# A change to a kernel

A Trainium2 kernel in Tile for eight cores. Each change is traced through the code before it is run; then its result is given, and at the end why.

## The inputs

From the reference program:

~~~python
D_MODEL = 1024
BATCH = 1
SEQ = 512
DEPTH = 1
N_MEM = 256
XATTN_HEADS = 4
XATTN_HEAD_DIM = D_MODEL // XATTN_HEADS
D_FF = 2816
GLA_HEADS = 4
GLA_DK = 64
GLA_DV = 128
GLA_KEY_W = GLA_HEADS * GLA_DK
GLA_VAL_W = GLA_HEADS * GLA_DV
GATE_RANK = 16
GATE_TAU = 16.0
CHUNK = 64
CONV_W = 512
CONV_K = 3
D_MIX = GLA_VAL_W + CONV_W
EPS = 1e-6
IN_SPLITS = (GLA_KEY_W, GLA_KEY_W, GLA_VAL_W, GLA_VAL_W, GATE_RANK, GATE_RANK,
             CONV_W, CONV_W, CONV_W)
D_IN = sum(IN_SPLITS)
kernel_name = "hybrid_gla_shortconv_macaron_memxattn"
_drawn_inputs = setup_float32
def setup_float32(seed: int = 0) -> dict:
    key = jax.random.key(0)
    ks = iter(jax.random.split(key, 40))
    def dense(shape, fan_in):
        return jax.random.normal(next(ks), shape, jnp.float32) * (fan_in ** -0.5)
    def gain(shape):
        return 1.0 + 0.02 * jax.random.normal(next(ks), shape, jnp.float32)
    def small(shape, scale=0.02, offset=0.0):
        return offset + scale * jax.random.normal(next(ks), shape, jnp.float32)
    L = DEPTH
    return {
        "x": jax.random.normal(next(ks), (BATCH, SEQ, D_MODEL), jnp.float32),
        "mem": jax.random.normal(next(ks), (BATCH, N_MEM, D_MODEL), jnp.float32),
        "ffn1_norm": gain((L, D_MODEL)),
        "ffn1_w_gate": dense((L, D_MODEL, D_FF), D_MODEL),
        "ffn1_w_up": dense((L, D_MODEL, D_FF), D_MODEL),
        "ffn1_w_down": dense((L, D_FF, D_MODEL), D_FF),
        "mix_norm": gain((L, D_MODEL)),
        "w_in": dense((L, D_MODEL, D_IN), D_MODEL),
        "gate_fwd_w": dense((L, GATE_RANK, GLA_KEY_W), GATE_RANK),
        "gate_fwd_b": small((L, GLA_KEY_W), 0.5, 1.0),
        "gate_bwd_w": dense((L, GATE_RANK, GLA_KEY_W), GATE_RANK),
        "gate_bwd_b": small((L, GLA_KEY_W), 0.5, 1.0),
        "gla_norm": gain((L, GLA_VAL_W)),
        "conv_w": dense((L, CONV_K, CONV_W), CONV_K),
        "conv_b": small((L, CONV_W)),
        "w_out": dense((L, D_MIX, D_MODEL), D_MIX),
        "xattn_norm": gain((L, D_MODEL)),
        "mem_norm": gain((L, D_MODEL)),
        "xattn_w_q": dense((L, D_MODEL, D_MODEL), D_MODEL),
        "xattn_w_kv": dense((L, D_MODEL, 2 * D_MODEL), D_MODEL),
        "xattn_w_o": dense((L, D_MODEL, D_MODEL), D_MODEL),
        "ffn2_norm": gain((L, D_MODEL)),
        "ffn2_w_gate": dense((L, D_MODEL, D_FF), D_MODEL),
        "ffn2_w_up": dense((L, D_MODEL, D_FF), D_MODEL),
        "ffn2_w_down": dense((L, D_FF, D_MODEL), D_FF),
        "final_norm": gain((D_MODEL,)),
    }
def setup_float32(seed=0):
    import zlib
    import numpy as np
    out = dict(_drawn_inputs(seed))
    spreads = {}
    factors = {'ffn1_norm': 4.826,
     'gate_bwd_w': 2.696,
     'gla_norm': 8.0,
     'conv_b': 5.562,
     'xattn_norm': 8.0,
     'mem_norm': 8.0,
     'ffn2_norm': 8.0,
     'final_norm': 2.805}
    for name, (base, spread) in spreads.items():
        noise = np.random.default_rng([zlib.crc32(name.encode()), seed]).standard_normal(out[name].shape)
        drawn = base * np.exp(spread * noise) if base else spread * noise
        out[name] = __import__('jax').numpy.asarray(drawn.astype(out[name].dtype))
    for name, factor in factors.items():
        out[name] = (out[name] * factor).astype(out[name].dtype)
    return out
def setup_inputs():
    return {k: jnp.asarray(v).astype(jnp.bfloat16) for k, v in setup_float32(0).items()}
~~~

## The kernel

This version passes the check below. Parts that the changes do not touch are left out, as marked.

~~~python
import concourse.bass as bass
import concourse.masks as masks
from concourse import mybir
BF = mybir.dt.bfloat16
F32 = mybir.dt.float32
HF = mybir.dt.float16
AF = mybir.ActivationFunctionType
OP = mybir.AluOpType
GROUP = [list(range(8))]
EPS = 1e-6
XS = 1.0 / 16
NB, BT = 2, 256
FT = [(0, 128), (128, 128), (256, 96)]
def input_shard_spec():
    a = ("core_a", "core_b", "hbm")
    h = ("core_a", "core_b")
    return {
        "ffn1_w_gate": (None, None, a), "ffn1_w_up": (None, None, a), "ffn1_w_down": (None, None, a),
        "ffn2_w_gate": (None, None, a), "ffn2_w_up": (None, None, a), "ffn2_w_down": (None, None, a),
        "mix_norm": (None, a), "xattn_norm": (None, a), "ffn2_norm": (None, a), "final_norm": (a,),
        "gate_fwd_w": (None, None, h), "gate_bwd_w": (None, None, h),
        "gate_fwd_b": (None, h), "gate_bwd_b": (None, h),
        "gla_norm": (None, a), "conv_w": (None, None, a), "conv_b": (None, a),
        "w_out": (None, None, a), "xattn_w_q": (None, None, h), "xattn_w_o": (None, h, None),
    }
def kernel(tc, ins, outs):
    nc = tc.nc
    ET = mybir.EngineType
    with (
        tc.sbuf_pool(name="w", bufs=1) as wp,
        tc.sbuf_pool(name="t", bufs=2) as tp,
        tc.psum_pool(name="pa", bufs=6) as pa,
        tc.psum_pool(name="pb", bufs=2) as pb,
    ):
        with tc.manual_schedule(engines={ET.PE, ET.DVE, ET.Activation, ET.Pool, ET.SP}):
            _body(tc, nc, ins, outs, wp, tp, pa, pb)
def _body(tc, nc, ins, outs, wp, tp, pa, pb):
    V, S, P, G, Q = nc.vector, nc.scalar, nc.tensor, nc.gpsimd, nc.sync
    mm = P.matmul
    def W(shape, dt, name, tag=None, bufs=None):
        return wp.tile(shape, dt, name=name, tag=tag or name, bufs=bufs)
    def PA(name="pa"):
        return pa.tile([128, 512], F32, name=name, tag="pa")
    def PB(name="pb"):
        return pb.tile([128, 512], F32, name=name, tag="pb")
    def PBh(name="pbh"):
        return pb.tile([128, 1024], HF, name=name, tag="pb")
    def PAb(name="pab"):
        return pa.tile([128, 1024], BF, name=name, tag="pa")
    def PBb(name="pbb"):
        return pb.tile([128, 1024], BF, name=name, tag="pb")
# ... lines 52 to 58 left out
    S.dma_start(out=rows8[:], in_=ins["ffn1_norm"][0].rearrange("(k p) -> k p", p=128))
    S.preload_act_table_set("natural_log_exp_and_others")
    xn = [W([128, 2, 2, 512], BF, f"xn{b}") for b in range(NB)]
    xsrc = ins["x"][0].rearrange("(t p) d -> p t d", p=128)
    wgu = [[W([128, 8, 352], BF, f"w{c}0", f"w{c}") for c in "gu"]]
    wdn = [W([128, 24, 128], BF, "wdn0", "wdn")]
    def ld_gu(i, k):
        for c in range(2):
            ld_g(i, c, k)
    def ld_g(i, c, k):
        src = ins[f"ffn{i + 1}_w_{'up' if c else 'gate'}"][0].rearrange("(k p) n -> p k n", p=128)
        Q.dma_start(out=wgu[i][c][:, k:k + 4, :], in_=src[:, k:k + 4, :])
    def ld_dn(i):
        src = ins[f"ffn{i + 1}_w_down"][0].rearrange("(r q) n -> q r n", q=352)
        s01 = src[0:256].rearrange("(p f) r n -> p r f n", f=2)
        Q.dma_start(out=wdn[i][:, 0:16, :].rearrange("p (r f) n -> p r f n", f=2), in_=s01)
        Q.dma_start(out=wdn[i][0:96, 16:24, :], in_=src[256:352, :, :])
    for h in range(2):
        Q.dma_start(out=xn[0][:, h, :, :], in_=xsrc[:, 0:2, h * 512:(h + 1) * 512])
# ... lines 78 to 92 left out
    def ld(dst, off, n):
        Q.dma_start(out=wi[:, :, dst:dst + n], in_=win[:, :, bass.ds(off, n)])
# ... lines 95 to 105 left out
    def pool_vectors():
        for i, nm in ((16, "mix_norm"), (17, "xattn_norm"), (18, "ffn2_norm")):
            G.dma_start(out=rows[i:i + 1, :], in_=ins[nm][:, :])
        G.dma_start(out=rows[19:20, :], in_=ins["final_norm"].rearrange("(a b) -> a b", a=1))
        G.dma_start(out=rows[21:22, 0:64], in_=ins["gla_norm"][:, :])
        G.dma_start(out=rows[21:22, 64:128], in_=ins["conv_b"][:, :])
    def mix_loads():
        V.memset(wi[0:1, 0, 128:129], 0.0)
        ld(128, hd * 64, 64)
        ld(192, 2592 + pid * 64, 64)
        ld(0, 1024 + pid * 64, 64)
        ld(64, 2080 + pid * 64, 64)
# ... lines 118 to 121 left out
    def late_loads():
        V.memset(wkv[0:1, 0, 0:1], 0.0)
        kvs = ins["xattn_w_kv"][0].rearrange("(k p) n -> p k n", p=128)
        Q.dma_start(out=wkv[:, :, 0:256], in_=kvs[:, :, bass.ds(hd * 256, 256)])
        Q.dma_start(out=wkv[:, :, 256:512], in_=kvs[:, :, bass.ds(1024 + hd * 256, 256)])
    def later_loads():
        for i in range(2):
            Q.dma_start(out=wout[64 * i:64 * i + 64, :, :],
                        in_=ins["w_out"][0, 512 * i:512 * i + 512, :].rearrange("(r p) n -> p r n", p=64))
        Q.dma_start(out=wq[:], in_=ins["xattn_w_q"][0].rearrange("(k p) n -> p k n", p=128))
        Q.dma_start(out=wo[:], in_=ins["xattn_w_o"][0].rearrange("(c p) n -> p c n", p=128))
    pidp = P.partition_id()
    jp = pidp % 2
    jv = V.partition_id() % 2
    ones = W([128, 128], BF, "ones")
    V.memset(ones[:], 1.0)
    mhalf = W([128, 2], F32, "mhalf")
    V.memset(mhalf[:], -0.5)
    quarter = W([8, 1], BF, "quarter")
    V.memset(quarter[:], XS * XS / 1024)
    onesh = W([128, 128], HF, "onesh")
    V.memset(onesh[:], 1.0)
    eps = W([128, 1], F32, "eps")
    V.memset(eps[:], EPS)
    epsx = W([128, 1], F32, "epsx")
    V.memset(epsx[:], EPS * XS * XS)
    c40 = W([128, 1], F32, "c40")
    V.memset(c40[:], 40.0)
    leig = W([128, 1], F32, "leig")
    V.memset(leig[:], -2.0794415416798357)
    ident = W([128, 128], HF, "ident")
    V.tensor_copy(ident[:], identb[:])
    carry = W([128, BT], F32, "carry")
    G.memset(carry[:], 1.0)
    G.memset(carry[:].rearrange("p (c t) -> p c t", t=64)[:, :, 0:1], 0.0)
    msk = W([128, 2, 128], BF, "msk")
    G.memset(msk[:], 1.0)
    G.affine_select(out=msk[:, 0, :], in_=msk[:, 0, :], compare_op=OP.is_ge, fill=0.0, base=0,
                    pattern=[[1, 128]], channel_multiplier=-1)
    G.affine_select(out=msk[:, 1, :], in_=msk[:, 1, :], compare_op=OP.is_ge, fill=0.0, base=0,
                    pattern=[[-1, 128]], channel_multiplier=1)
    G.memset(msk[0:64, 0, 64:128], 0.0)
    G.memset(msk[64:128, 1, 0:64], 0.0)
    g8 = W([128, 8], F32, "g8")
    gc = W([128, 32], F32, "gc")
    g8m = W([128, 8], F32, "g8m")
    gx = W([128, 4], F32, "gx")
    gx0 = W([128, 1], F32, "gx0")
    g3h = W([128, 1], F32, "g3h")
    xg3 = [W([128, BT], F32, f"xg3{b}") for b in range(NB)]
    def columns_first():
        ps = PBb()
        P.transpose(ps[:, 0:8], rows8[:], identb[0:8, 0:8])
        V.tensor_scalar(out=g8[:], in0=ps[:, 0:8], scalar1=XS, scalar2=None, op0=OP.mult)
    def columns_rest():
        ps = PBb()
        P.transpose(ps[:, 0:32], rows[:, :], identb[0:32, 0:32])
        V.tensor_copy(gc[:], ps[:, 0:32])
        V.tensor_scalar(out=gx[:], in0=gc[:, 16:20], scalar1=XS, scalar2=None, op0=OP.mult)
        V.tensor_scalar(out=gx0[:], in0=gc[:, 16:17], scalar1=0.5, scalar2=None, op0=OP.mult)
        V.tensor_scalar(out=g3h[:], in0=gc[:, 19:20], scalar1=0.5, scalar2=None, op0=OP.mult)
        V.tensor_scalar(out=g8m[:], in0=gc[:, 8:16], scalar1=XS, scalar2=None, op0=OP.mult)
    actg = [[W([m, 8, BT], HF, f"actg{f}{b}") for f, (o, m) in enumerate(FT)] for b in range(NB)]
    mixg = [W([128, 8, BT], HF, f"mixg{b}") for b in range(NB)]
    every = [[W([128, 8, BT], HF, f"ev{s}{b}") for b in range(NB)] for s in range(2)]
    ev8 = [[W([8, BT], BF, f"evq{s}{b}") for b in range(NB)] for s in range(2)]
    every += every
    ev8 += ev8
    evl = [[every[1][b][:].rearrange("p r f -> p (r f)")[:, t * 1024:(t + 1) * 1024].rearrange("p (r f) -> p r f", r=8)
            for t in range(2)] for b in range(NB)]
    evql = [[W([8, 128], BF, f"evql{b}{t}") for t in range(2)] for b in range(NB)]
    vwog = W([128, 8, 128], HF, "vwog")
    flat = lambda ll: [t[:] for l in ll for t in l]
    xT = [W([128, 8, BT], HF, f"xT{b}") for b in range(NB)]
    memT = W([128, 8, 256], HF, "memT")
    xres = [[W([128, BT], F32, f"xres{s}{b}", f"xres{b}", 2) for b in range(NB)] for s in range(4)]
    bc = {}
    col = {}
    def turn(src, h, ps):
        for k in range(4):
            for i in range(2):
                P.transpose(ps[:, (2 * k + i) * 128:(2 * k + i + 1) * 128], src[:, h, i, k * 128:(k + 1) * 128], identb[:])
        return ps
    def turned(ps, dst, g, h, act=False):
        if act:
            for k in range(4):
                S.activation(out=dst[:, 4 * h + k, :], in_=ps[:, k * BT:(k + 1) * BT], func=AF.Copy, scale=g[:, 4 * h + k:4 * h + k + 1])
            return
        V.tensor_tensor(out=dst[:, 4 * h:4 * h + 4, :], in0=ps[:].rearrange("p (k t) -> p k t", k=4),
                        in1=g[:, 4 * h:4 * h + 4].unsqueeze(2).to_broadcast([128, 4, BT]), op=OP.mult)
    def row_sums(src, t, ss):
        junk = tp.tile([128, 2, 512], BF, name="junk", tag="junk", bufs=1)
        S.activation(out=junk[:], in_=src[:, :, t, :], func=AF.Square, accum_out=ss[:, t % 2:t % 2 + 1])
    def rstd16(key, ss):
        l = tp.tile([128, 2], F32, name="ssl")
        S.activation(out=l[:], in_=ss[:], func=AF.Ln, scale=XS * XS / 1024, bias=epsx[:])
        c = W([128, 2], F32, f"col{key}")
        S.activation(out=c[:], in_=l[:], func=AF.Exp, scale=-0.5)
        col[key] = c
        return c
    dgs = {}
    def diag(key):
        dg = dgs[key] = tp.tile([128, 2, 128], HF, name="dg")
        for t in range(2):
            V.tensor_scalar(out=dg[:, t, :], in0=ident[:], scalar1=col[key][:, t:t + 1], scalar2=None, op0=OP.mult)
    def col_to_rows(key, name=None):
        ps = PB("bcx")
        mm(ps[:, 0:BT], onesh[:], dgs[key][:].rearrange("p a b -> p (a b)"), start=True, stop=True)
        bc[key] = W([128, BT], F32, f"bc{key}") if name is None else W([128, BT], F32, name[0], name[1], bufs=name[2])
        S.copy(bc[key][:], ps[:, 0:BT])
    def residual_T():
        ps = PBb("res")
        off = (pidp // 4) * 1024 + (pidp % 4) * 128
        for b in range(NB):
            for t in range(2):
                P.transpose(ps[:, (2 * b + t) * 128:(2 * b + t + 1) * 128], xn[b][:].rearrange("p h t d -> p (h t d)")[:, bass.ds(off + t * 512, 128)], identb[:])
        return ps
    with tc.collective(
        replica_groups=GROUP, sems=26,
        shared_outs=flat(actg) + [t[:] for t in mixg] + flat(every[0:2]) + flat(ev8[0:2]) + flat(evql) + [vwog[:]],
    ) as cc:
        nsem = [0]
        def send(dst, src, repeat, group=None):
            if group is None:
                group = [1]
            if len(group) == 1:
                group += [cc.sems[nsem[0]], 0]
                nsem[0] += 1
            group[2] += cc.remote_dma_broadcast_einops(dst, src, remote_sem=group[1], repeat=repeat)
            group.append(dst)
            if len(group) == 3 + group[0]:
                cc.wait_inc(group[1], group[2], acquire=group[3:])
        def gu_mm(i, rhs, f, c, ps, ks):
            o, m = FT[f]
            for k in ks:
                mm(ps[:m, 0:BT], wgu[i][c][:, k, f:256:2] if f < 2 else wgu[i][c][:, k, 256:352], rhs[:, k, :], start=k == 0, stop=k == 7)
        def gu_sil(f, pg, r):
            o, m = FT[f]
            gs = tp.tile([128, BT], F32, name="gs")
            V.tensor_tensor(out=gs[:m], in0=pg[:m, 0:BT], in1=r[:m, :], op=OP.mult)
            sil = tp.tile([128, BT], HF, name="sil")
            S.activation(out=sil[:m], in_=gs[:m], func=AF.Silu)
            return sil
        def gu_fin(b, f, sil, pu, group):
            o, m = FT[f]
            act = tp.tile([128, BT], HF, name="act", bufs=4)
            V.scalar_tensor_tensor(out=act[:m], in0=pu[:m, 0:BT], scalar=XS, in1=sil[:m], op0=OP.mult, op1=OP.mult)
            send(actg[b][f][:], act[:m], "R p f -> S p R f", group)
        def gu_act(b, f, pg, pu, r, group):
            gu_fin(b, f, gu_sil(f, pg, r), pu, group)
        def gu(i, b, rhs, r, groups, fs=range(3)):
            for f in fs:
                pg, pu = PA("pg"), PA("pu")
                gu_mm(i, rhs, f, 0, pg, range(8))
                gu_mm(i, rhs, f, 1, pu, range(8))
                gu_act(b, f, pg, pu, r, groups[f])
        def down_mm(i, b, ps, fs=range(3), c0=0, c1=BT, Rs=range(8)):
            for f in fs:
                o, m = FT[f]
                for R in Rs:
                    mm(ps[:, c0:c1], wdn[i][:m, 2 * R + f if f < 2 else 16 + R, :], actg[b][f][:, R, c0:c1],
                       start=f == 0 and R == 0, stop=f == 2 and R == 7)
            return ps
        xg = {}
        def gained(s, b):
            t = xg[(s, b)] = tp.tile([128, BT], F32, name="xg", bufs=2)
            V.tensor_scalar(out=t[:], in0=xres[s][b][:], scalar1=gx[:, s:s + 1], scalar2=None, op0=OP.mult)
        def update(s, b, ps, scale, r, mid=None, late=False):
            y = ps[:, 0:BT]
            if r is not None:
                t = tp.tile([128, BT], F32, name="ybc")
                V.tensor_tensor(out=t[:], in0=y, in1=r[:], op=OP.mult)
                y = t[:]
            pay = tp.tile([128, BT], HF, name="pay")
            V.scalar_tensor_tensor(out=pay[:], in0=y, scalar=gx[:, s:s + 1] if scale == 1.0 else gx0[:], in1=xg[(s, b)][:], op0=OP.mult, op1=OP.add)
            pair = [2] if s == 0 or s == 2 and b == 0 else None
            send(every[s][b][:], pay[:], "R p f -> S p R f", pair)
            xnew = xres[s + 1][b]
            V.scalar_tensor_tensor(out=xnew[:], in0=y, scalar=scale, in1=xres[s][b][:], op0=OP.mult, op1=OP.add)
            sq = tp.tile([128, BT], BF, name="sq")
            if late:
                mid()
            S.activation(out=sq[:], in_=xnew[:], func=AF.Square)
            if mid is not None and not late:
                mid()
            pq = PB("ssq")
            mm(pq[0:1, 0:BT], ones[:, 0:1], sq[:], start=True, stop=True)
            sqr = tp.tile([1, BT], BF, name="sqr")
            V.tensor_copy(sqr[:], pq[0:1, 0:BT])
            send(ev8[s][b][:], sqr[:], "R p f -> S (R p) f", pair)
        def last(b, t, ps, r, mids, end):
            sl = slice(t * 128, t * 128 + 128)
            y = tp.tile([128, 128], F32, name="ybc", tag="ybcl")
            V.tensor_tensor(out=y[:], in0=ps[:, sl], in1=r[:, sl], op=OP.mult)
            xgo = tp.tile([128, 128], HF, name="xgo")
            xnew = tp.tile([128, 128], F32, name="xlast")
            def pre():
                V.scalar_tensor_tensor(out=xgo[:], in0=y[:], scalar=g3h[:], in1=xg3[b][:, sl], op0=OP.mult, op1=OP.add)
            if not end:
                pre()
            V.scalar_tensor_tensor(out=xnew[:], in0=y[:], scalar=0.5 / XS, in1=xres[3][b][:, sl], op0=OP.mult, op1=OP.add)
            if end:
                pre()
            sq = tp.tile([128, 128], BF, name="sql")
            S.activation(out=sq[:], in_=xnew[:], func=AF.Square)
            if end:
                pq = PB("ssq")
                mm(pq[0:1, 0:128], ones[:, 0:1], sq[:], start=True, stop=True)
                sqr = tp.tile([1, 128], BF, name="sqrl")
                V.tensor_copy(sqr[:], pq[0:1, 0:128])
                send(evql[b][t][:], sqr[:], "R p f -> S (R p) f")
                pt = PBh()
                P.transpose(pt[:, 0:128], xgo[:], ident[:])
                pay = tp.tile([128, 128], HF, name="payl")
                V.tensor_copy(pay[:], pt[:, 0:128])
                send(evl[b][t][:], pay[:], "R p f -> S p R f")
                for m in mids:
                    m()
                return
            mids[0]()
            pt = PBh()
            P.transpose(pt[:, 0:128], xgo[:], ident[:])
            pay = tp.tile([128, 128], HF, name="payl")
            V.tensor_copy(pay[:], pt[:, 0:128])
            pair = [2]
            send(evl[b][t][:], pay[:], "R p f -> S p R f", pair)
            mids[1]()
            pq = PB("ssq")
            mm(pq[0:1, 0:128], ones[:, 0:1], sq[:], start=True, stop=True)
            sqr = tp.tile([1, 128], BF, name="sqrl")
            V.tensor_copy(sqr[:], pq[0:1, 0:128])
            send(evql[b][t][:], sqr[:], "R p f -> S (R p) f", pair)
            mids[2]()
        fc = {}
        def final_c(b, t):
            ps = PB("rmsc")
            mm(ps[:, 0:1], evql[b][t][:], ones[0:8, 0:1], start=True, stop=True)
            l = tp.tile([128, 1], F32, name="rcl1")
            S.activation(out=l[:], in_=ps[:, 0:1], func=AF.Ln, scale=XS * XS / 1024, bias=epsx[:])
            c = fc[(b, t)] = tp.tile([128, 1], F32, name="rcf", bufs=4)
            S.activation(out=c[:], in_=l[:], func=AF.Exp, scale=-0.5)
        def final(b, t, n):
            c = fc[(b, t)]
            ot = tp.tile([128, 8, 128], BF, name="ot", bufs=4)
            src = evl[b][t]
            V.tensor_scalar(out=ot[:, 0:n, :], in0=src[:, 0:n, :], scalar1=c[:], scalar2=None, op0=OP.mult)
            if n < 8:
                S.activation(out=ot[:, n:8, :], in_=src[:, n:8, :], func=AF.Copy, scale=c[:])
            Q.dma_start(out=outs[0][0, b * BT + t * 128:b * BT + (t + 1) * 128, :], in_=ot[:].rearrange("p r d -> p (r d)"))
        def rms_rows(s, b):
            ps = PB("rms")
            mm(ps[:, 0:BT], ones[0:8, :], ev8[s][b][:], start=True, stop=True)
            l = tp.tile([128, BT], F32, name="rl")
            S.activation(out=l[:], in_=ps[:, 0:BT], func=AF.Ln, scale=XS * XS / 1024, bias=epsx[:])
            r = W([128, BT], F32, f"bc{s}{b}", f"bcs{b}", 2)
            S.activation(out=r[:], in_=l[:], func=AF.Exp, scale=-0.5)
            return r
        def rms_pool(s, b):
            ps = PB("rmsc")
            for t in range(2):
                mm(ps[:, t:t + 1], ev8[s][b][:, t * 128:(t + 1) * 128], quarter[:], start=True, stop=True)
            l = tp.tile([128, 2], F32, name="rcl")
            V.tensor_scalar(out=l[:], in0=ps[:, 0:2], scalar1=EPS * XS * XS, scalar2=None, op0=OP.add)
            c = col[(s, b)] = W([128, 2], F32, f"rc{s}{b}")
            G.tensor_tensor(out=c[:], in0=l[:], in1=mhalf[:], op=OP.pow)
        def rms_cols(s, b):
            ps = PB("rmsc")
            for t in range(2):
                mm(ps[:, t:t + 1], ev8[s][b][:, t * 128:(t + 1) * 128], ones[0:8, 0:1], start=True, stop=True)
            l = tp.tile([128, 2], F32, name="rcl")
            S.activation(out=l[:], in_=ps[:, 0:2], func=AF.Ln, scale=XS * XS / 1024, bias=epsx[:])
            c = W([128, 2], F32, f"rc{s}{b}")
            S.activation(out=c[:], in_=l[:], func=AF.Exp, scale=-0.5)
            return c
        sall = W([128, 8, 128], BF, "sall")
        G.memset(sall[:, 0, :], 0.0)
        qf = W([128, 512], BF, "qf")
        qb = W([128, 512], BF, "qb")
        G.memset(qf[64:128, :], 0.0)
        G.memset(qb[0:64, :], 0.0)
        kin = W([128, 512], BF, "kin")
        dec = W([128, 8], F32, "dec")
        decs = W([128, 8], F32, "decs")
        vt = W([128, 4, 128], HF, "vt")
        u = W([128, 514], HF, "u")
        G.memset(u[64:128, 0:1], 0.0)
        G.memset(u[64:128, 513:514], 0.0)
        pkn = W([128, 512], HF, "pkn")
        kTzs = [W([128, 2, 2, 128], BF, f"kTz{b}") for b in range(NB)]
        for b in range(NB):
            G.memset(kTzs[b][:], 0.0)
        rsl = W([128, 512], HF, "rsl")
        attm = W([128, 4, 2, 128], BF, "attm")
        mix = W([128, 512], HF, "mix")
        dcw = W([128, 3, 128], BF, "dcw")
        G.memset(u[0:64, :], 0.0)
        G.memset(dcw[:], 0.0)
        pool_vectors()
        dS = {}
        mx_ = {0: {}, 1: {}}
        def proj(ps, b, c, m, ks=range(8)):
            for k in ks:
                mm(ps[:m, 0:BT], wi[:, k, c:c + m], every[0][b][:, k, :], start=k == 0, stop=k == 7)
        def mix_vz(b):
            d = mx_[b]
            pv = d["pv"] = PA("pv")
            for t in range(2):
                for k in range(8):
                    mm(pv[:, t * 160:(t + 1) * 160], every[0][b][:, k, t * 128:(t + 1) * 128], wi[:, k, 384:544], start=k == 0, stop=k == 7)
        def mix_zs(b):
            d = mx_[b]
            pv = d["pv"]
            zs = d["zs"] = tp.tile([128, 2, 32], HF, name="zs")
            V.tensor_tensor(out=zs[:], in0=pv[:, 0:320].rearrange("p (t n) -> p t n", t=2)[:, :, 0:32],
                            in1=d["col"][:].unsqueeze(2).to_broadcast([128, 2, 32]), op=OP.mult)
        def mix_zT(b):
            d = mx_[b]
            pz = PBh("pz")
            for t in range(2):
                P.transpose(pz[0:32, t * 128:(t + 1) * 128], d["zs"][:, t, :], ident[:])
            d["zT"] = tp.tile([32, BT], HF, name="zT")
            V.tensor_copy(d["zT"][:], pz[0:32, 0:BT])
        def mix_rows(b):
            mx_[b]["bc"] = rms_rows(0, b)
        def mix_k(b, mids):
            d = mx_[b]
            pk = d["pk"] = PA("pk")
            proj(pk, b, 256, 128, range(2))
            mids[0]()
            proj(pk, b, 256, 128, range(2, 5))
            mids[1]()
            proj(pk, b, 256, 128, range(5, 8))
        def mix_pkn(b):
            d = mx_[b]
            V.tensor_tensor(out=pkn[:, b * BT:b * BT + BT], in0=d["pk"][:, 0:BT], in1=d["bc"][:], op=OP.mult)
        def mix_gate(b):
            d = mx_[b]
            pG = PB("pG")
            mm(pG[:, 0:BT], wg2[:, 0, :], d["zT"][:], start=True, stop=False)
            mm(pG[:, 0:BT], wg2[:, 1, :], d["zT"][:, ::-1], start=False, stop=True)
            gb = gc[:, 20:21]
            e1 = tp.tile([128, BT], F32, name="e1")
            S.activation(out=e1[:], in_=pG[:, 0:BT], func=AF.Abs, bias=gb)
            S.activation(out=e1[:], in_=e1[:], func=AF.Exp, scale=-1.0)
            S.activation(out=e1[:], in_=e1[:], func=AF.Ln, bias=1.0)
            d["e1"], d["pG"] = e1, pG
        def mix_g1(b):
            d = mx_[b]
            g1 = d["g1"] = tp.tile([128, BT], F32, name="g1")
            V.tensor_scalar(out=g1[:], in0=d["pG"][:, 0:BT], scalar1=gc[:, 20:21], scalar2=0.0, op0=OP.add, op1=OP.min)
        def mix_scan(b, mid=None):
            d = mx_[b]
            g1 = d["g1"]
            V.tensor_tensor(out=g1[:], in0=g1[:], in1=d["e1"][:], op=OP.subtract)
            if mid is not None:
                mid()
            cum = d["cum"] = tp.tile([128, BT], F32, name="cum")
            V.tensor_tensor_scan(out=cum[:], data0=carry[:], data1=g1[:], initial=0.0, op0=OP.mult, op1=OP.add)
        def mix_em(b):
            d = mx_[b]
            em = d["em"] = tp.tile([128, BT], F32, name="em")
            S.activation(out=em[:], in_=d["cum"][:], func=AF.Exp, scale=-1.0 / 16)
            cch = d["cum"][:].rearrange("p (c t) -> p c t", t=64)
            S.activation(out=dec[0:64, 4 * b:4 * b + 4], in_=cch[0:64, :, 63], func=AF.Exp, scale=1.0 / 16)
            S.activation(out=dec[64:128, 4 * b:4 * b + 4], in_=cch[64:128, ::-1, 63], func=AF.Exp, scale=1.0 / 16)
        def mix_decs(b):
            G.tensor_copy(decs[0:64, 4 * b:4 * b + 4], dec[0:64, 4 * b:4 * b + 4])
            G.tensor_copy(decs[64:128, 4 - 4 * b:8 - 4 * b], dec[64:128, 4 * b:4 * b + 4][:, ::-1])
        def mix_ep(b):
            d = mx_[b]
            ep = d["ep"] = tp.tile([128, BT], F32, name="ep")
            S.activation(out=ep[:], in_=d["cum"][:], func=AF.Exp, scale=1.0 / 16, bias=leig[:])
        def mix_kin(b):
            d = mx_[b]
            cols = slice(b * BT, b * BT + BT)
            em = d["em"]
            G.tensor_tensor(out=kin[0:64, cols], in0=pkn[0:64, cols], in1=em[0:64, :], op=OP.mult)
            V.tensor_tensor(out=kin[64:128, cols], in0=pkn[0:64, cols], in1=em[64:128, ::-1], op=OP.mult)
        def mix_kst(b):
            d = mx_[b]
            cols = slice(b * BT, b * BT + BT)
            kst = d["kst"] = tp.tile([128, 4, 64], BF, name="kst")
            V.tensor_tensor(out=kst[:], in0=kin[:, cols].rearrange("p (c t) -> p c t", t=64),
                            in1=dec[:, 4 * b:4 * b + 4].unsqueeze(2).to_broadcast([128, 4, 64]), op=OP.mult)
        def mix_q(b):
            d = mx_[b]
            d["pq"] = PA("pq")
            proj(d["pq"], b, 128, 128)
        def mix_pqn(b):
            d = mx_[b]
            pq = d["pq"]
            d["pqn"] = tp.tile([128, BT], HF, name="pqn")
            V.tensor_tensor(out=d["pqn"][:], in0=pq[:, 0:BT], in1=d["bc"][:], op=OP.mult)
        def mix_qin(b):
            d = mx_[b]
            cols = slice(b * BT, b * BT + BT)
            G.tensor_tensor(out=qf[0:64, cols], in0=d["pqn"][0:64, :], in1=d["ep"][0:64, :], op=OP.mult)
            V.tensor_tensor(out=qb[64:128, cols], in0=d["pqn"][0:64, :], in1=d["ep"][64:128, ::-1], op=OP.mult)
        def mix_col(b):
            mx_[b]["col"] = rms_cols(0, b)
        def mix_vt(b):
            d = mx_[b]
            c, pv = d["col"], d["pv"]
            for t in range(2):
                n = 2 * b + t
                S.activation(out=vt[:, n, :], in_=pv[:, t * 160 + 32:(t + 1) * 160], func=AF.Copy, scale=c[:, t:t + 1])
        def mix_kT(b):
            d = mx_[b]
            pt = PBb("pt")
            for t in range(2):
                P.transpose(pt[:, t * 128:(t + 1) * 128], d["kst"][:, 2 * t:2 * t + 2, :].rearrange("p a b -> p (a b)"), identb[:])
            kTz = d["kT"] = kTzs[b]
            for e in range(2):
                sl = slice(64 * e, 64 * e + 64)
                S.copy(kTz[sl, :, e, :], pt[sl, 0:256].rearrange("p (t k) -> p t k", t=2))
        def mix_dS(b):
            d = mx_[b]
            for n in range(4 * b, 4 * b + 4):
                t, e = n % 4 // 2, n % 2
                for lanes, i in ((slice(0, 64), n), (slice(64, 128), 7 - n)):
                    if i // 4 not in dS:
                        dS[i // 4] = PA("pS")
                    mm(dS[i // 4][lanes, i % 4 * 128:(i % 4 + 1) * 128], d["kT"][:, t, e, lanes], vt[:, 2 * b + t, :], start=True, stop=True)
        def mix_att(b):
            d = mx_[b]
            pat = PA("pat")
            for e, qx in ((0, qf), (1, qb)):
                for t in range(2):
                    sl = slice(b * BT + t * 128, b * BT + (t + 1) * 128)
                    mm(pat[:, (2 * t + e) * 128:(2 * t + e + 1) * 128], kin[:, sl], qx[:, sl], start=True, stop=True)
            d["pat"] = pat
        def mix_attm(b):
            pat = mx_[b]["pat"]
            V.tensor_tensor(out=attm[:, 2 * b:2 * b + 2, :, :], in0=pat[:].rearrange("p (t e c) -> p t e c", t=2, e=2),
                            in1=msk[:].unsqueeze(1).to_broadcast([128, 2, 2, 128]), op=OP.mult)
        def mix_r(b):
            d = mx_[b]
            c0 = b * BT
            cols = slice(c0, c0 + BT)
            pr = d["pr"] = PA("pr")
            proj(pr, b, 0, 128)
        def mix_rcg(b):
            d = mx_[b]
            pr = d["pr"]
            c0 = b * BT
            rcg = d["rcg"] = tp.tile([128, BT], HF, name="rcg")
            V.tensor_tensor(out=rcg[:], in0=pr[:, 0:BT], in1=d["bc"][:], op=OP.mult)
        def mix_ucg(b):
            d, c0 = mx_[b], b * BT
            G.tensor_tensor(out=u[64:128, 1 + c0:1 + c0 + BT], in0=d["rcg"][64:128, :], in1=d["pqn"][64:128, :], op=OP.mult)
        def mix_clamp(b):
            rcg = mx_[b]["rcg"]
            e2 = mx_[b]["e2"] = tp.tile([64, BT], F32, name="e2")
            S.activation(out=e2[:], in_=rcg[0:64, :], func=AF.Relu, bias=c40[0:64, :])
        def mix_silu(b):
            rcg, e2 = mx_[b]["rcg"], mx_[b]["e2"]
            S.activation(out=e2[:], in_=e2[:], func=AF.Exp, scale=-1.0, bias=c40[0:64, :])
            S.activation(out=e2[:], in_=e2[:], func=AF.Ln, bias=1.0)
            e3 = tp.tile([64, BT], HF, name="e3")
            S.activation(out=e3[:], in_=e2[:], func=AF.Exp, scale=-1.0)
            mx_[b]["e3"] = e3
        def mix_rsl(b):
            rcg, e3 = mx_[b]["rcg"], mx_[b]["e3"]
            G.tensor_tensor(out=rsl[0:64, b * BT:b * BT + BT], in0=rcg[0:64, :], in1=e3[:], op=OP.mult)
        def states(lo, hi):
            for i in range(lo, hi):
                V.scalar_tensor_tensor(out=sall[:, i + 1, :], in0=sall[:, i, :], scalar=decs[:, i:i + 1],
                                       in1=dS[i // 4][:, i % 4 * 128:(i % 4 + 1) * 128], op0=OP.mult, op1=OP.add)
        def conv_w():
            for i in range(3):
                V.tensor_scalar(out=dcw[64:128, i, 64:128], in0=identb[64:128, 64:128], scalar1=gc[64:128, 22 + i:23 + i], scalar2=None, op0=OP.mult)
        def conv():
            pc = PB("pc")
            for i in range(3):
                mm(pc[:], dcw[:, i, :], u[:, i:i + 512], start=i == 0, stop=i == 2)
            V.scalar_tensor_tensor(out=mix[64:128, :], in0=pc[64:128, :], scalar=gc[64:128, 21:22], in1=pkn[64:128, :], op0=OP.add, op1=OP.mult)
        def mix_av(b):
            d = mx_[b]
            po = d["po"] = PA("po")
            for t in range(2):
                n = 2 * b + t
                o = po[:, t * 128:(t + 1) * 128]
                mm(o, vt[:, n, :], attm[:, n, 0, :], start=t == 0, stop=False)
                mm(o, vt[:, n, :], attm[:, n, 1, :], start=False, stop=False)
        def mix_as(b):
            po = mx_[b]["po"]
            for t in range(2):
                n = 2 * b + t
                for e in range(2):
                    ch = 2 * n + e
                    oc = po[:, t * 128 + e * 64:t * 128 + (e + 1) * 64]
                    sl = slice(ch * 64, (ch + 1) * 64)
                    mm(oc, sall[:, ch, :], qf[:, sl], start=False, stop=False)
                    mm(oc, sall[:, 7 - ch, :], qb[:, sl], start=False, stop=t == 1 and e == 1)
        def mix_sq(b):
            d = mx_[b]
            d["sqo"] = tp.tile([128, BT], BF, name="sqo")
            S.activation(out=d["sqo"][:], in_=d["po"][:, 0:BT], func=AF.Square)
        def mix_pn(b):
            d = mx_[b]
            pn = d["pn"] = PB("pn")
            mm(pn[:, 0:BT], ones[:], d["sqo"][:], start=True, stop=True)
        def mix_a1(b):
            d = mx_[b]
            a1 = d["a1"] = tp.tile([64, BT], F32, name="a1")
            V.scalar_tensor_tensor(out=a1[:], in0=d["po"][0:64, 0:BT], scalar=gc[0:64, 21:22], in1=rsl[0:64, b * BT:b * BT + BT], op0=OP.mult, op1=OP.mult)
        def mix_norm(b):
            d = mx_[b]
            c0 = b * BT
            l = tp.tile([128, BT], F32, name="rl")
            S.activation(out=l[0:64, :], in_=d["pn"][0:64, 0:BT], func=AF.Ln, scale=1.0 / 128, bias=eps[0:64, :])
            S.activation(out=l[0:64, :], in_=l[0:64, :], func=AF.Exp, scale=-0.5)
            V.tensor_tensor(out=mix[0:64, c0:c0 + BT], in0=d["a1"][:], in1=l[0:64, :], op=OP.mult)
            send(mixg[b][:], mix[:, c0:c0 + BT], "R p f -> S p R f")
        def mix_out(b):
            ps = PA("pw")
            for R in range(8):
                mm(ps[:, 0:BT], wout[:, R, :], mixg[b][:, R, :], start=R == 0, stop=R == 7)
            return ps
        kTm = W([128, 2, 256], HF, "kTm")
        vTm = W([128, 2, 128], HF, "vTm")
        vwo = xT[1][:, 0:4, :].rearrange("p a b -> p (a b)").rearrange("p (s n) -> p s n", s=8)
        def mem_rms():
            ss = W([128, 2], F32, "ssm")
            for t in range(2):
                row_sums(memn, t, ss)
            rstd16("m", ss)
        def mem_k(c):
            ps = PB("pkm") if c else PA("pkm")
            for k in range(8):
                mm(ps[:, 0:256], wkv[:, k, c * 128:(c + 1) * 128], memT[:, k, :], start=k == 0, stop=k == 7)
            return lambda: V.scalar_tensor_tensor(out=kTm[:, c, :], in0=ps[:, 0:256], scalar=1.0 / 16, in1=bc["m"][:], op0=OP.mult, op1=OP.mult)
        def mem_v():
            ps = PA("pvm")
            for c in range(2):
                for k in range(8):
                    mm(ps[:, c * 128:(c + 1) * 128], wkv[:, k, 256 + c * 128:256 + (c + 1) * 128], memT[:, k, bass.ds(jp * 128, 128)], start=k == 0, stop=k == 7)
            return ps
        def mem_vT(ps):
            V.tensor_tensor(out=vTm[:], in0=ps[:, 0:256].rearrange("p (c m) -> p c m", c=2),
                            in1=bc["m"][:, bass.ds(jv * 128, 128)].unsqueeze(1).to_broadcast([128, 2, 128]), op=OP.mult)
        def mem_vo():
            pss = []
            for n in range(2):
                ps = PA("pvo")
                for c in range(2):
                    mm(ps[:], vTm[:, c, :], wo[:, c, n * 512:(n + 1) * 512], start=c == 0, stop=c == 1)
                pss.append(ps)
            return pss
        def mem_vo_out(pss):
            S.copy(vwo[:, 0:4, :].rearrange("p s n -> p (s n)"), pss[0][:])
            S.copy(vwo[:, 4:8, :].rearrange("p s n -> p (s n)"), pss[1][:])
        def mem_vo_send():
            sem = cc.sems[nsem[0]]
            nsem[0] += 1
            inc = cc.remote_dma_broadcast_einops(vwog[:], vwo[:], remote_sem=sem, rearrange="R p S n -> S p R n")
            cc.wait_inc(sem, inc, acquire=[vwog[:]])
        xa = {0: {}, 1: {}}
        wqT = memn[:].rearrange("p h t d -> p (h t d)").rearrange("p (c i) -> p c i", c=2)
        wqk = xT[0]
        def wq_T(c):
            ps = PAb("pwqT")
            for k in range(8):
                P.transpose(ps[:, k * 128:(k + 1) * 128], wq[:, k, c * 128:(c + 1) * 128], identb[:])
            return ps
        def wq_k(n):
            ps = PA("pwqk")
            for k in range(2):
                for c in range(2):
                    mm(ps[:, k * 256:(k + 1) * 256], wqT[:, c, (2 * n + k) * 128:(2 * n + k + 1) * 128], kTm[:, c, :], start=c == 0, stop=c == 1)
            return ps
        def wq_k_out(n, ps, act):
            (S.copy if act else V.tensor_copy)(wqk[:, 2 * n:2 * n + 2, :].rearrange("p k m -> p (k m)"), ps[:])
        def xa_rc(b):
            ps = PB("rmsx")
            mm(ps[:, 0:1], ev8[1][b][:, bass.ds(jp * 128, 128)], ones[0:8, 0:1], start=True, stop=True)
            l = tp.tile([128, 1], F32, name="rxl")
            S.activation(out=l[:], in_=ps[:, 0:1], func=AF.Ln, scale=XS * XS / 1024, bias=epsx[:])
            c = xa[b]["rc"] = tp.tile([128, 1], F32, name="rx")
            S.activation(out=c[:], in_=l[:], func=AF.Exp, scale=-0.5)
        def xa_s(b, mid=lambda: None):
            d = xa[b]
            psc = PA("psc")
            for k in range(8):
                mm(psc[:, 0:256], every[1][b][:, k, bass.ds(jp * 128, 128)], wqk[:, k, :], start=k == 0, stop=k == 7)
            mid()
            mx = tp.tile([128, 1], F32, name="mx")
            V.reduce_max(mx[:], psc[:, 0:256], axis=mybir.AxisListType.X, negate=True)
            V.tensor_tensor(out=mx[:], in0=mx[:], in1=d["rc"][:], op=OP.mult)
            d["pr"] = tp.tile([128, 256], HF, name="pr")
            d["sm"] = tp.tile([128, 1], F32, name="sm")
            S.activation(out=d["pr"][:], in_=psc[:, 0:256], func=AF.Exp, scale=d["rc"][:], bias=mx[:], accum_out=d["sm"][:])
        def xa_p(b):
            d = xa[b]
            V.reciprocal(d["sm"][:], d["sm"][:])
            V.tensor_scalar(out=d["pr"][:], in0=d["pr"][:], scalar1=d["sm"][:], scalar2=None, op0=OP.mult)
        def xa_v(b):
            d = xa[b]
            pt = PBh("pt2")
            for c in range(2):
                P.transpose(pt[:, c * 128:(c + 1) * 128], d["pr"][:, c * 128:(c + 1) * 128], ident[:])
            pT = d["pT"] = tp.tile([128, 2, 128], HF, name="pT")
            V.tensor_copy(pT[:].rearrange("p a b -> p (a b)"), pt[:, 0:256])
        def xa_send(b):
            send(mixg[b][:], xa[b]["pT"][:].rearrange("p c t -> p (c t)"), "R p f -> S p R f")
        def xa_out(b):
            ps = PA("px")
            for h in range(4):
                for c in range(2):
                    mm(ps[:, 0:BT], vwog[:, 2 * h + c, :], mixg[b][:, 2 * h:2 * h + 2, c * 128:(c + 1) * 128],
                       start=h == 0 and c == 0, stop=h == 3 and c == 1)
            return ps
        def heat(n):
            wps = PA("warm")
            for i in range(n):
                mm(wps[:, 0:256], warm[:, 0:128], warm[:], start=True, stop=True)
        heat(7)
        ssx = [W([128, 2], F32, f"ssx{b}") for b in range(NB)]
        p0 = turn(xn[0], 0, PBb())
        columns_first()
# ... lines 742 to 745 left out
        turned(p1, xT[0], g8, 1)
        for b in range(NB):
            row_sums(xn[b], 0, ssx[b])
            row_sums(xn[b], 1, ssx[b])
# ... lines 750 to 777 left out
        gu(0, 1, xT[1], bc["x1"], grp, (0,))
        for b in range(NB):
            V.tensor_copy(xres[0][b][:], pres[:, b * BT:(b + 1) * BT])
        gu(0, 1, xT[1], bc["x1"], grp, (1,))
# ... lines 782 to 789 left out
        down_mm(0, 0, pd0)
        update(0, 0, pd0, 0.5 / XS, bc["x0"], lambda: down_mm(0, 1, pd1, (0, 1)))
        turned(turn(memn, 1, PAb()), memT, g8m, 1, True)
        turned(turn(memn, 0, PAb()), memT, g8m, 0)
        down_mm(0, 1, pd1, (2,))
        mix_col(0)
        update(0, 1, pd1, 0.5 / XS, bc["x1"], lambda: (mix_vz(0), mix_zs(0), mix_rows(0)))
        mix_k(0, (lambda: mix_zT(0), lambda: mix_gate(0)))
        mix_loads()
        late_loads()
# ... lines 800 to 807 left out
        mix_vz(1)
        mix_scan(0, lambda: mix_zs(1))
        mix_rows(1)
        mix_em(0)
        mix_k(1, (lambda: (mix_zT(1), mix_kin(0), mix_decs(0), mix_kst(0)), lambda: (mix_gate(1), mix_g1(1))))
        mix_pkn(1)
        mix_vt(0)
# ... lines 815 to 886 left out
        def mid1():
            wq_k_out(1, k1, False)
            wq_k_out(2, k2, True)
            k3.append(wq_k(3))
        update(1, 1, pw1, 1.0, None, mid1)
        wq_k_out(3, k3[0], True)
        pw0 = mix_out(0)
        update(1, 0, pw0, 1.0, None, lambda: (xa_rc(1), xa_s(1)))
        xa_p(1)
        heat(8)
# ... lines 897 to 904 left out
        xa_p(0)
        update(2, 1, px1, 1.0, None, lambda: (xa_v(0), heat(4)))
        xa_send(0)
        heat(6)
        pg, pu = PA("pg"), PA("pu")
        gu_mm(1, every[2][1], 0, 0, pg, range(8))
        r1 = rms_rows(2, 1)
        S.preload_act_table_set("silu_and_others")
        gu_mm(1, every[2][1], 0, 1, pu, range(8))
        grp = [[3]] * 3
        px0 = xa_out(0)
        sil = gu_sil(0, pg, r1)
        pu0 = pu
        pg, pu = PA("pg"), PA("pu")
        def mid2():
            gu_mm(1, every[2][1], 1, 0, pg, range(8))
            gu_mm(1, every[2][1], 1, 1, pu, range(4))
        update(2, 0, px0, 1.0, None, mid2)
        gu_fin(1, 0, sil, pu0, grp[0])
        gu_mm(1, every[2][1], 1, 1, pu, range(4, 8))
        gu_act(1, 1, pg, pu, r1, grp[1])
        wdn.append(W([128, 24, 128], BF, "wdn1", "wdn"))
        V.memset(wdn[1][0:1, 0, 0:1], 0.0)
        ld_dn(1)
        pg, pu = PA("pg"), PA("pu")
        gu_mm(1, every[2][1], 2, 0, pg, range(8))
        gu_mm(1, every[2][1], 2, 1, pu, range(8))
        rms_pool(2, 0)
        gu_act(1, 2, pg, pu, r1, grp[2])
        diag((2, 0))
        for b in range(NB):
            V.tensor_scalar(out=xg3[b][:], in0=xres[3][b][:], scalar1=gx[:, 3:4], scalar2=None, op0=OP.mult)
        pg, pu = PA("pg"), PA("pu")
        gu_mm(1, every[2][0], 0, 0, pg, range(8))
        gu_mm(1, every[2][0], 0, 1, pu, range(8))
        col_to_rows((2, 0), ("bc20", "bcs0", 2))
        r0 = bc[(2, 0)]
        grp = [[3]] * 3
        gu_act(0, 0, pg, pu, r0, grp[0])
        gu(1, 0, every[2][0], r0, grp, (1, 2))
        S.preload_act_table_set("natural_log_exp_and_others")
        parts = [(b, t) for b in (1, 0) for t in range(2)]
        pds = [down_mm(1, 1, PA("pd"), c0=0, c1=128)]
        def next_down(i, fs, Rs=range(8)):
            if i < 4:
                b, t = parts[i]
                if len(pds) == i:
                    pds.append(PA("pd"))
                down_mm(1, b, pds[i], fs, t * 128, t * 128 + 128, Rs)
        for i, (b, t) in enumerate(parts):
            if i == 2:
                final_c(*parts[0])
            last(b, t, pds[i], r1 if b else r0, (
                lambda: (next_down(i + 1, (0, 1)), final(*parts[0], 5) if i == 2 else None),
                lambda: (next_down(i + 1, (2,), range(4)), final(*parts[1], 5) if i == 3 else None),
                lambda: (final_c(*parts[1]) if i == 2 else None, next_down(i + 1, (2,), range(4, 8)))), i == 3)
        final_c(*parts[2])
        final(*parts[2], 5)
        final_c(*parts[3])
        final(*parts[3], 6)
~~~

## The check

Each version is built for the chip and then run in the instruction-level simulator with its race detector on. The run must end, and the outputs must be finite and agree with the reference within bounds. A version can fail by a data race, a semaphore race, a deadlock, NaN or inf, wrong values, a read of memory that it has not written, or a refusal by the build. The simulator fills memory that was never written with NaN and refuses most reads of bytes that still belong to an earlier tile. Tile gives a tile its slot at its first write; tiles of one tag take their slots in the order in which the code first writes them, while other ready work may be reordered; a deadlock over slots is found when the kernel is built.

## Change 1, to the kernel above

~~~diff
--- before.py
+++ after.py
@@ -187,9 +187,9 @@
     ev8 = [[W([8, BT], BF, f"evq{s}{b}") for b in range(NB)] for s in range(2)]
     every += every
     ev8 += ev8
-    evl = [[every[1][b][:].rearrange("p r f -> p (r f)")[:, t * 1024:(t + 1) * 1024].rearrange("p (r f) -> p r f", r=8)
-            for t in range(2)] for b in range(NB)]
-    evql = [[W([8, 128], BF, f"evql{b}{t}") for t in range(2)] for b in range(NB)]
+    evl = [[buf[:].rearrange("p r f -> p (r f)")[:, 0:8 * 130].rearrange("p (r f) -> p r f", r=8)
+            for buf in (every[1][b], mixg[b])] for b in range(NB)]
+    evss = W([128, 8, 1], F32, "evss")
     vwog = W([128, 8, 128], HF, "vwog")
     flat = lambda ll: [t[:] for l in ll for t in l]
     xT = [W([128, 8, BT], HF, f"xT{b}") for b in range(NB)]
@@ -238,7 +238,7 @@
         return ps
     with tc.collective(
         replica_groups=GROUP, sems=26,
-        shared_outs=flat(actg) + [t[:] for t in mixg] + flat(every[0:2]) + flat(ev8[0:2]) + flat(evql) + [vwog[:]],
+        shared_outs=flat(actg) + [t[:] for t in mixg] + flat(every[0:2]) + flat(ev8[0:2]) + [evss[:], vwog[:]],
     ) as cc:
         nsem = [0]
         def send(dst, src, repeat, group=None):
@@ -324,49 +324,46 @@
                 pre()
             sq = tp.tile([128, 128], BF, name="sql")
             S.activation(out=sq[:], in_=xnew[:], func=AF.Square)
-            if end:
-                pq = PB("ssq")
-                mm(pq[0:1, 0:128], ones[:, 0:1], sq[:], start=True, stop=True)
-                sqr = tp.tile([1, 128], BF, name="sqrl")
-                V.tensor_copy(sqr[:], pq[0:1, 0:128])
-                send(evql[b][t][:], sqr[:], "R p f -> S (R p) f")
+            pay = tp.tile([128, 130], HF, name="payl")
+            ssq = pay[:, 128:130].bitcast(F32)
+            def turn_pay():
                 pt = PBh()
                 P.transpose(pt[:, 0:128], xgo[:], ident[:])
-                pay = tp.tile([128, 128], HF, name="payl")
-                V.tensor_copy(pay[:], pt[:, 0:128])
-                send(evl[b][t][:], pay[:], "R p f -> S p R f")
-                for m in mids:
-                    m()
+                V.tensor_copy(pay[:, 0:128], pt[:, 0:128])
+            def sums():
+                pq = PB("ssq")
+                mm(pq[:, 0:1], sq[:], ones[:, 0:1], start=True, stop=True)
+                V.tensor_copy(ssq, pq[:, 0:1])
+            mids[0]()
+            if end:
+                sums()
+                send(evss[:], ssq, "R p f -> S p R f")
+                turn_pay()
+                send(evl[b][t][:, :, 0:128], pay[:, 0:128], "R p f -> S p R f")
                 return
-            mids[0]()
-            pt = PBh()
-            P.transpose(pt[:, 0:128], xgo[:], ident[:])
-            pay = tp.tile([128, 128], HF, name="payl")
-            V.tensor_copy(pay[:], pt[:, 0:128])
-            pair = [2]
-            send(evl[b][t][:], pay[:], "R p f -> S p R f", pair)
+            turn_pay()
             mids[1]()
-            pq = PB("ssq")
-            mm(pq[0:1, 0:128], ones[:, 0:1], sq[:], start=True, stop=True)
-            sqr = tp.tile([1, 128], BF, name="sqrl")
-            V.tensor_copy(sqr[:], pq[0:1, 0:128])
-            send(evql[b][t][:], sqr[:], "R p f -> S (R p) f", pair)
+            sums()
+            send(evl[b][t], pay[:], "R p f -> S p R f")
             mids[2]()
         fc = {}
-        def final_c(b, t):
-            ps = PB("rmsc")
-            mm(ps[:, 0:1], evql[b][t][:], ones[0:8, 0:1], start=True, stop=True)
+        def final_c(b, t, ss=None):
+            if ss is None:
+                ss = evl[b][t].bitcast(F32)[:, :, 64]
+            j = tp.tile([128, 8], F32, name="ssj")
+            ps = tp.tile([128, 1], F32, name="sst")
+            S.activation(out=j[:], in_=ss, func=AF.Copy, accum_out=ps[:])
             l = tp.tile([128, 1], F32, name="rcl1")
-            S.activation(out=l[:], in_=ps[:, 0:1], func=AF.Ln, scale=XS * XS / 1024, bias=epsx[:])
+            S.activation(out=l[:], in_=ps[:], func=AF.Ln, scale=XS * XS / 1024, bias=epsx[:])
             c = fc[(b, t)] = tp.tile([128, 1], F32, name="rcf", bufs=4)
             S.activation(out=c[:], in_=l[:], func=AF.Exp, scale=-0.5)
         def final(b, t, n):
             c = fc[(b, t)]
             ot = tp.tile([128, 8, 128], BF, name="ot", bufs=4)
             src = evl[b][t]
-            V.tensor_scalar(out=ot[:, 0:n, :], in0=src[:, 0:n, :], scalar1=c[:], scalar2=None, op0=OP.mult)
+            V.tensor_scalar(out=ot[:, 0:n, :], in0=src[:, 0:n, 0:128], scalar1=c[:], scalar2=None, op0=OP.mult)
             if n < 8:
-                S.activation(out=ot[:, n:8, :], in_=src[:, n:8, :], func=AF.Copy, scale=c[:])
+                S.activation(out=ot[:, n:8, :], in_=src[:, n:8, 0:128], func=AF.Copy, scale=c[:])
             Q.dma_start(out=outs[0][0, b * BT + t * 128:b * BT + (t + 1) * 128, :], in_=ot[:].rearrange("p r d -> p (r d)"))
         def rms_rows(s, b):
             ps = PB("rms")
@@ -956,9 +953,10 @@
                 final_c(*parts[0])
             last(b, t, pds[i], r1 if b else r0, (
                 lambda: (next_down(i + 1, (0, 1)), final(*parts[0], 5) if i == 2 else None),
-                lambda: (next_down(i + 1, (2,), range(4)), final(*parts[1], 5) if i == 3 else None),
+                lambda: next_down(i + 1, (2,), range(4)),
                 lambda: (final_c(*parts[1]) if i == 2 else None, next_down(i + 1, (2,), range(4, 8)))), i == 3)
+        final(*parts[1], 5)
         final_c(*parts[2])
-        final(*parts[2], 5)
-        final_c(*parts[3])
+        final(*parts[2], 7)
+        final_c(*parts[3], evss[:, :, 0])
         final(*parts[3], 6)
~~~

### Trace

1. The diff in order.
 - `evl`: `evl[b][0]` becomes the first 1040 HF elements of `every[1][b]`, `evl[b][1]` the first 1040 of `mixg[b]`, both seen as [128, 8, 130]. The four `evql` tiles go; `evss` [128, 8, 1] F32 is new.
 - `shared_outs`: `evql` out, `evss` in.
 - `last`: `payl` grows to [128, 130] HF, its last two elements seen as one F32; the sum-of-squares matmul swaps operands; parts 0 to 2 use one send, part 3 two.
 - `final_c`: a ScalarE accumulate replaces the matmul over `evql`.
 - `final`: reads columns 0:128 only.
 - Tail: `final(*parts[1], 5)` moves after the loop; part 2 splits at 7 instead of 5.

2. Shapes of the new views. `every[1][b]` and `mixg[b]` are [128, 8, 256] HF, 2048 elements per partition; 8*130 = 1040 fits. Row r starts at byte 260r, a multiple of 4. `evl[b][t].bitcast(F32)` has rows of 65 words, and index 64 is bytes 256 to 259, the place of `pay[:, 128:130]`. Writer and reader agree. `mixg` is defined above `evl`, so the name exists.

3. The new sums. `mm(pq[:, 0:1], sq[:], ones[:, 0:1], ...)` has K = 128 features, M = 128 tokens, N = 1. Lhs transposed times ones puts token i's sum on partition i, which matches `pay`, the transpose of `xgo`, with tokens on partitions. The output is one F32 column in one bank with start and stop set, so it stands alone. `V.tensor_copy(ssq, pq[:, 0:1])` reads PSUM F32 and writes 4 aligned SBUF bytes. Legal.

4. The receiving side. `S.activation(out=j[:], in_=ss, func=AF.Copy, accum_out=ps[:])` sums eight F32 values, one per core. The Trainium skill on ScalarE activation tables says the accumulator adds the fp32 results along the free dimension and works the same whichever table is read; Copy is filler in every set. Then Ln with `XS * XS / 1024` and `epsx`, then Exp with -0.5, as before. The value differs from the old one only by skipping a BF16 rounding. Every column of `ss` is written by one core's send, so none is left at the fill value.

5. Semaphores. Before: parts 0, 1, 2 took one pair each, part 3 took two. Now parts 0, 1, 2 call `send` without a group, one semaphore each; part 3 calls it twice. Five both times, within the unchanged `sems=26`. Each of these `send` calls adds the semaphore, its increments and dst, reaches length 3 + 1 = 4, and calls `wait_inc` at once. None of these five semaphores is shared by two sends.

6. Can a peer write into `mixg[1]` while this core's `xa_out(1)` still reads it? Core A sends part (1, 1) after `down_mm(1, 1, ...)`, which reads `actg[1]` from all cores. Core X's `actg[1]` payload comes from `gu_mm(1, every[2][1], ...)`, and `every[2][1]` carries X's own `update(2, 1, px1, ...)`, whose DVE reads of `px1` follow X's matmuls over `mixg[1]`. So X's read precedes X's `actg` send, which A acquires before part (1, 1). The chain holds. For `mixg[0]`: X's `px0` feeds `update(2, 0)`, then `every[2][0]`, then `actg[0]`, then A's `down_mm` for (0, 1). The same chain closes it.

7. `every[1][b]` now receives 1040 elements for t = 0 alone. Its last printed readers are `xa_s(b)` matmuls, upstream of `xa_send`, `mixg`, `px` and `update(2, b)`. The same causal chain covers the wider range; t = 0 and t = 1 no longer share a buffer, so the 16 extra elements cannot overlap the other half.

8. Trips of the loop. i = 0: `mids[0]` runs `next_down(1, (0, 1))`, then `turn_pay`, four more matmuls, `sums`, one send of 130 columns, four last matmuls. Both parts of `pay` are written by DVE before the send reads them. i = 2: `final_c(*parts[0])` waits on ScalarE for data that every core sent in its i = 0, before its own wait, so no cycle; `final(*parts[0], 5)` finds `fc[(1, 0)]`, and `final_c(*parts[1])` runs in `mids[2]`. i = 3: `mids[0]` calls `next_down(4, ...)`, which does nothing as 4 is not below 4. `sums`, send to `evss`, `turn_pay`, send of columns 0:128. The return skips `mids[1]` and `mids[2]`, both no-ops at i = 3. Part 1's `final` now stands after the loop, once.

9. At i = 3 `turn_pay` writes `pay[:, 0:128]` while the DMA of `ssq` may still read bytes 256 to 259. Is that a conflict? The bytes are disjoint, so no hazard on memory. `evl[0][1][:, :, 0:128]` leaves column 128 unwritten by this send; `final_c(*parts[3], evss[:, :, 0])` takes `evss` and `final` takes 0:128, so the stale columns have no reader.

10. Slots. `payl` has two slots: part 2 takes part 0's once its send has read it, and that send waits on nothing later. `ssj` and `sst` are used up within one `final_c`. PB tiles: `pt` is copied out before the next two are needed. `ot` and `rcf` have four slots for four parts. Space: four 256-byte `evql` tiles and two 256-byte `sqrl` slots go; the new tiles are far smaller, so usage falls.

11. The send of `pay` moves F32 bits as HF elements. The low half of an F32 can be an fp16 NaN pattern (bits 14 to 10 all set). Would that count as NaN on the way? Source and destination are both HF, so no cast changes the bits, and every compute reader sees that place through the F32 view only. The Trainium skill does not say how a pure copy of such bits is checked; this stays a residual risk.

12. Weighing. Shapes, token layout, semaphores, remote write ordering and slots all close. The riskiest access is the remote write into `mixg[b]`, closed by the chain from `xa_out` through `update(2, b)` and `actg` to `down_mm`. The half-word NaN pattern is the only thing not settled by a printed line. The forecast is that the version runs and agrees with the reference.

Verdict before the run: it passes the check (chance of passing: 70 in 100).

### Result

The version produced NaN or inf.

~~~text
concourse.bass_interp.WorkerFailure: Worker process crashed during simulation: 1 (exit code 1), 3 (exit code 1), 4 (exit code 1), 5 (exit code 1), 6 (exit code 1), 7 (exit code 1)
Worker 1 raised bass_rust.NonfiniteError: payl_1467 has 5 nan elements, 0.030048076923076924%
(The other workers' errors are in this exception's `raised`, and on stderr.)
~~~

## Trying a fix

Step 11: the 5 NaN elements of `payl_1467` are 5 of 128 * 130 = 16640, the quoted 0.030048 percent, so `pay` is judged as HF, where the low half of an F32 sum is arbitrary. A repair must make both halves finite in HF and F32.

~~~diff
--- before.py
+++ after.py
@@ -334,5 +334,6 @@
                 pq = PB("ssq")
                 mm(pq[:, 0:1], sq[:], ones[:, 0:1], start=True, stop=True)
-                V.tensor_copy(ssq, pq[:, 0:1])
+                V.memset(pay[:, 128:129], 0.0)
+                V.tensor_copy(pay[:, 129:130].bitcast(BF), pq[:, 0:1])
             mids[0]()
             if end:
~~~

Column 128 becomes zero and column 129 holds the sum rounded to BF16, so the pair still reads as that sum in F32. As HF the upper half is NaN or inf only for sums of about 2 to the power 121 or more. The rounding equals that of the old `sqrl`; offsets, sends and `evss` stay. The remaining risk is a race or a view fault that the NaN check hid, chiefly in the remote writes or the strided F32 reads. Chance of passing: 82 in 100.

The patched version passed the check.

The run confirms that a zero low half and a BF16 high half pass the check; the patched version was not run on a chip. The patch only quiets the check. Every compute reader of the packed sum took it as F32, and source and destination of the send are both HF, so no cast would have changed its bits. The patch gives up the low 16 bits of each sum, in part 3 too. "A repair must make both halves finite in HF" is too strong: a separate F32 tile with its own send should also serve, though that was not run.

## Why change 1 failed

The case turns on the dtype under which a plain copy is judged. An fp16 is NaN when bits 14 to 10 are all set and the fraction is not zero; fraction bits of a float32 look so in about 1 case of 32, roughly 4 of 128 rows. The message counts 5 of the 16640 HF elements of `payl`, so the simulator tested the payload as HF, although no arithmetic takes the bits as fp16. The message does not name the instruction at which the test was made, and the run does not separate a test of the sent view from one of the tile, both HF here.

The trace in hindsight. Step 11 found the place and asked the right question, then left it open: "how a pure copy of such bits is checked; this stays a residual risk". The forecast then leaned, without support, on a move between two HF views not being inspected. The check as printed forbids NaN, and the sent view `pay[:]` is HF.

The step also formed no count. With 128 sums per payload, three such payloads per core and eight cores, a pattern with chance near 1/32 is practically certain to occur, so the risk was no remote one. Step 12 repeated it as "the only thing not settled" and still forecast a pass.

Step 3 checked the aligned write of `ssq` but not the dtype under which the next reader takes those bytes. Step 9 named only column 128 as unwritten by part 3's send; columns 128 and 129 both are. The earlier kernel was protected because `sqr` travelled in its own BF tile to `evql`.

To carry over. When a change packs float32 values into an fp16 tile by bitcast and sends the whole tile, check the dtype of the tile and of the sent view, and count how many low halves would read as fp16 NaN; where both are fp16, as here, the simulator rejects them even in a plain copy.
